# A change to a kernel

A Trainium2 kernel in raw Bass for eight cores. Each change is traced through the code before it is run; then its result is given, and at the end why.

## The inputs

From the reference program:

~~~python
D_MODEL = 1024
BATCH = 8
SEQ = 2048
DEPTH = 4
FOX_HEAD_DIM = 64
FOX_WIDTH = D_MODEL // 2
N_FOX_HEADS = FOX_WIDTH // FOX_HEAD_DIM
CONV_WIDTH = D_MODEL // 2
CONV_KERNEL = 3
N_MEM_HEADS = 4
MEM_HEAD_DIM = 128
MEM_WIDTH = N_MEM_HEADS * MEM_HEAD_DIM
MEM_TOKENS = 256
D_FF = -(-(8 * D_MODEL) // (3 * 256)) * 256
Q_BLOCK = 128
EPS = 1e-6
IN_SPLITS = (FOX_WIDTH, FOX_WIDTH, FOX_WIDTH, N_FOX_HEADS, CONV_WIDTH, CONV_WIDTH, CONV_WIDTH, D_MODEL, D_MODEL)
IN_WIDTH = sum(IN_SPLITS)
kernel_name = "fox_shortconv_gated_hybrid"
def setup_inputs(seed: int = 0) -> dict:
    key = jax.random.key(seed)
    ks = jax.random.split(key, 24)
    L, D = DEPTH, D_MODEL
    def w(k, shape, fan_in):
        return jax.random.normal(k, shape, jnp.float32) * (fan_in ** -0.5)
    def gain(k, shape):
        return 1.0 + 0.05 * jax.random.normal(k, shape, jnp.float32)
    return {
        "x": jax.random.normal(ks[0], (BATCH, SEQ, D), jnp.float32),
        "mem": jax.random.normal(ks[1], (BATCH, MEM_TOKENS, D), jnp.float32),
        "norm_mix": gain(ks[2], (L, D)),
        "w_in": w(ks[3], (L, D, IN_WIDTH), D),
        "b_f": 2.0 + 0.5 * jax.random.normal(ks[4], (L, N_FOX_HEADS), jnp.float32),
        "q_gain": gain(ks[5], (L, FOX_HEAD_DIM)),
        "k_gain": gain(ks[6], (L, FOX_HEAD_DIM)),
        "conv_w": w(ks[7], (L, CONV_KERNEL, CONV_WIDTH), CONV_KERNEL),
        "w_up_a": w(ks[8], (L, FOX_WIDTH, D), FOX_WIDTH),
        "w_up_b": w(ks[9], (L, CONV_WIDTH, D), CONV_WIDTH),
        "w_o": w(ks[10], (L, D, D), 2 * D),
        "norm_mem_q": gain(ks[11], (L, D)),
        "norm_mem_kv": gain(ks[12], (L, D)),
        "w_cq": w(ks[13], (L, D, MEM_WIDTH), D),
        "w_ckv": w(ks[14], (L, D, 2 * MEM_WIDTH), D),
        "cq_gain": gain(ks[15], (L, MEM_HEAD_DIM)),
        "ck_gain": gain(ks[16], (L, MEM_HEAD_DIM)),
        "w_co": w(ks[17], (L, MEM_WIDTH, D), MEM_WIDTH),
        "norm_ffn": gain(ks[18], (L, D)),
        "w_gu": w(ks[19], (L, D, 2 * D_FF), D),
        "w_down": w(ks[20], (L, D_FF, D), D_FF),
    }
~~~

## The kernel

This version passes the check below. Parts that the changes do not touch are left out, as marked.

~~~python
import numpy as np
# ... lines 2 to 8 stand in the diff
F32 = mybir.dt.float32
BF16 = mybir.dt.bfloat16
AF = mybir.ActivationFunctionType
ALU = mybir.AluOpType
D = 1024
T = 2048
DEPTH = 4
# ... lines 16 to 23 left out
PV_N = 196
# ... lines 25 to 36 left out
        for pr in range(4):
# ... lines 38 to 40 left out
def _host_pvec(inp):
    pv = np.zeros((128, PV_N), np.float32)
# ... lines 43 to 60 left out
def _host_panels(inp):
    w_in, ck = _rows(inp["w_in"], 8), _rows(inp["w_ckv"], 8)
# ... lines 63 to 66 left out
    out = {
        "qkv": [cols(w_in, [i * 512 + p * 128 for i in range(3)], 128) for p in range(4)],
        "conv": [cols(w_in, [1544 + i * 512 + c * 128 for i in range(3)], 128) for c in range(4)],
        "gate": [np.concatenate([cols(w_in, [3080 + m * 128, 4104 + m * 128], 128), cols(uab, [m * 128, D + m * 128], 128)],
# ... lines 71 to 73 left out
        "ck": [cols(ck, [n * 256], 256) for n in range(2)],
        "cv": [cols(ck, [512 + n * 256], 256) for n in range(2)],
        "co": [cols(co, [n * 512], 512) for n in range(2)],
        "gu": [cols(gu, [c * 128, DFF + c * 128], 128) for c in range(22)],
# ... lines 78 to 84 stand in the diff
        self.nc, self.es = nc, es
        self.sems, self.n, self.count_at = {}, {}, {}
    def mark(self, name, *key, by=1):
        if name not in self.sems:
            self.sems[name] = self.es.enter_context(self.nc.semaphore("s_" + name))
        self.n[name] = self.n.get(name, 0) + by
        self.count_at[(name,) + key] = self.n[name]
        return self.sems[name], by
    def restart(self):
        self.n = {}
class Inst:
    def then_inc(self, sem, by):
        return self
# ... lines 98 to 102 left out
class Queue:
    def __init__(self, e, points):
        self.e, self.points, self.counting, self.come = e, points, isinstance(e, Counting), {}
    def wait_ge(self, name, *key):
        if self.counting:
            return
        v = self.points.count_at[(name,) + key]
        if self.come.get(name, 0) < v:
            self.e.wait_ge(self.points.sems[name], v)
            self.come[name] = v
    def free(self, place):
        for point in place[1]:
            self.wait_ge(*point)
        return place[0]
# ... lines 117 to 132 stand in the diff
    l: int
    a: tuple
    r: dict
class Weights:
    def __init__(self, add, order):
        self.add, self.order, self.next = add, order, 0
        self.busy, self.free_at = [False] * NW, [None] * NW
        self.cursor, self.at, self.used = 0, {}, []
    def pump(self):
        while self.next < len(self.order):
# ... lines 143 to 147 left out
            before = []
# ... lines 149 to 156 left out
    def need(self, l, what, *a):
        key = (l, what) + a
        if key not in self.used:
            self.used.append(key)
        if not self.order:
            return 0
        assert key in self.at, ("no place for a panel before its use", key, self.busy, self.order[self.next])
        return self.at[key]
    def release(self, point, l, what, *a):
        if not self.order:
            return
        s = self.at[(l, what) + a]
        for q in range(s, s + PANELS[what][2]):
            self.busy[q], self.free_at[q] = False, point
        self.pump()
def plan(order=()):
    out = []
    bank_free = {}
    def add(kind, l, a, **res):
        out.append(Unit(kind, l, a, res))
    W = Weights(add, order)
# ... lines 178 to 228 stand in the diff
        for m in range(8):
            proj(l, 0, m, tb, W.need(l, "wo", m // 2, tb // 2), b6)
            if tb % 2 == 1 and m % 2 == 1:
                W.release(("pe_out", l, 0, m, tb), l, "wo", m // 2, tb // 2)
    def co(l, tb, m0, m1):
        for m in range(m0, m1):
            proj(l, 1, m, tb, W.need(l, "co", m // 4, tb // 2), b6)
            if tb % 2 == 1 and m % 4 == 3:
                W.release(("pe_out", l, 1, m, tb), l, "co", m // 4, tb // 2)
    def down(l, part, tbs, again):
        for mp in range(4):
            w = W.need(l, "down", part * 4 + mp, again)
            for m in (2 * mp, 2 * mp + 1):
                for tb in tbs:
                    proj(l, 2 + part, m, tb, w, b8)
            W.release(("pe_out", l, 2 + part, m, tb), l, "down", part * 4 + mp, again)
            yield
    def ffn(l, c, tb, again, last):
        add("ffn", l, (c, tb), w=W.need(l, "gu", c, again), Bg=b8.take(("act_silu", l, c, tb)),
            Bu=b8.take(("dve_act", l, c, tb)), t=tmp.take(("dve_act", l, c, tb)))
        if last:
# ... lines 250 to 268 stand in the diff
    def cqs(l, half):
        for n in range(half * 8, half * 8 + 9):
            if n < half * 8 + 8:
                h = n % 4
                add("mq1", l, (n,), w=W.need(l, "cq", h // 2, half), B=b6.take(("dve_mq", l, n)), q=sq.take(("pe_mqst", l, n)))
                if n % 8 == 5 or n % 8 == 7:
                    W.release(("pe_mq", l, n), l, "cq", h // 2, half)
# ... lines 276 to 281 left out
    def steps(l, half, others):
# ... lines 283 to 288 left out
        for _ in others:
            pass
    def run(pieces, n=1):
        for _ in range(n):
            next(pieces, None)
    W.pump()
    for tb in range(4):
# ... lines 296 to 378 stand in the diff
                for tb in (2 * half, 2 * half + 1):
                    add("gate", l, (m, tb), w=w, Bga=b6.take(("act_ga", l, m, tb)), Bua=b6.take(("dve_ma", l, m, tb)),
                        Bgb=b6.take(("act_gb", l, m, tb)), Bub=b6.take(("dve_mb", l, m, tb)),
                        ta=tmp.take(("dve_merge", l, m, tb)), tb=tmp.take(("dve_merge", l, m, tb)))
                    if tb % 2 == 1:
                        W.release(("pe_ub", l, m, tb), l, "gate", m, half)
                    yield
        kv = memkv(l)
        for n, _ in enumerate(gates_of(0)):
            if n >= 2:
                run(kv)
        for _ in kv:
# ... lines 391 to 443 left out
        for _ in e:
# ... lines 445 to 451 left out
        for _ in down(l, 0, (0, 1, 2, 3), 0):
# ... lines 453 to 456 left out
        for _ in down(l, 1, (0, 1), 0):
# ... lines 458 to 466 left out
        for _ in d:
# ... lines 468 to 470 left out
    if not order:
        return plan(tuple(W.used))
    return out
def build():
    nc = bass.Bass("TRN2", target_bir_lowering=False)
    x_d = nc.dram_tensor("x", [4, 128, 8, 512], F32, kind="ExternalInput").ap()
# ... lines 477 to 483 stand in the diff
    with ExitStack() as es:
        def sb(name, shape, dt):
            return es.enter_context(nc.sbuf_tensor(name, shape, dt))
        hT = sb("hT", [128, 8, T], F32)
        uT = sb("uT", [128, 8, T], BF16)
        KV = sb("KV", [128, 24576], BF16)
        WS = sb("WS", [128, NW * 1024], BF16)
        tmp = sb("tmp", [128, 4, 512], F32)
        PT = sb("PT", [128, 4, 2, 512], BF16)
        PS = sb("PS", [128, 2, 2, 512], BF16)
        sq = sb("sq", [128, 2, 512], BF16)
# ... lines 495 to 506 stand in the diff
        K = [KV[:, s * 2048:(s + 1) * 2048] for s in range(2)]
        V = [KV[:, 4096 + s * 2048:4096 + (s + 1) * 2048].rearrange("p (i c) -> p i c", c=128) for s in range(2)]
        MERGED = KV[:, 0:8192].rearrange("p (c t) -> p c t", c=8)
        QA = KV[:, 8192:16384].rearrange("p (c t) -> p c t", c=4)
        COUT = KV[:, 16384:24576].rearrange("p (c t) -> p c t", c=4)
        ACTT = KV[:, 0:22528].rearrange("p (c t) -> p c t", c=11)
        XBf = XB[:, :, :].rearrange("p a b -> p (a b)").bitcast(BF16)
        KMT = XBf[:, 0:1024].rearrange("p (h t) -> p h t", h=4)
# ... lines 515 to 520 stand in the diff
            return slice(tb * 512, (tb + 1) * 512)
        def panel(w, cols, off, kc, n):
            return WS[:, w * 1024:w * 1024 + cols].rearrange("p (k n) -> p k n", k=kc)[:, :, off:off + n]
        pts = Points(nc, es)
        mark = pts.mark
        units = plan()
        loads, qbank = {}, {}
        LAST = (3, 3, 7)
        def tensor_program(pe):
            def proj(b, wv, rhs, nk, u_of, *done):
# ... lines 531 to 534 left out
                i.then_inc(*mark(*done))
            def loaded(w):
                pe.wait_ge(f"dma_w{w}", *loads[w])
            for u in units:
# ... lines 539 to 541 left out
                elif k == "norm_b":
                    w, tb = a
                    b = pe.free(r["B"])
                    for n in range(4):
                        pe.wait_ge("dve_nsum", l, w, tb, n // 2)
                        i = pe.e.matmul(ps[:, b, :], lhsT=ONESD, rhs=PT[:, normp[(l, w, tb)][n // 2 * 2], n % 2, :], start=n == 0,
                                        stop=n == 3)
                    i.then_inc(*mark("pe_nst", l, w, tb))
# ... lines 550 to 559 stand in the diff
                    b = pe.free(r["B"])
                    loaded(r["w"])
                    proj(b, panel(r["w"], 3072, which * 128, 8, 128), lambda c: uT[:, c, tbs(tb)], 8, (l, 0, tb), "pe_qk", l, *a)
                elif k == "qk_b":
                    b = pe.free(r["B"])
                    pe.wait_ge("act_qsq", l, *a)
                    pe.e.matmul(ps[:, b, :], lhsT=BD64, rhs=sq[:, qsq[(l,) + a], :], start=True,
                                stop=True).then_inc(*mark("pe_qst", l, *a))
                elif k == "v":
# ... lines 569 to 578 left out
                    i.then_inc(*mark("pe_v", l, pr, g))
                elif k == "score":
                    pr, j, ii = a
                    for w in (0, 1):
                        pe.wait_ge("dve_qk", l, pr, j, w)
# ... lines 584 to 587 left out
                    for n in range(2):
                        i = 2 * ii + n
                        c0 = 128 * max(i - 4 * j, 0)
                        b = pe.free(r["B"][n])
                        for hh in range(2):
                            h = slice(64 * hh, 64 * hh + 64)
                            pe.e.matmul(ps[:, b + hh, c0:512], lhsT=K[pr % 2][h, i * 128:(i + 1) * 128],
                                        rhs=QA[h, pr, j * 512 + c0:(j + 1) * 512], start=True, stop=False)
                    for n in range(2):
                        c0 = 128 * max(2 * ii + n - 4 * j, 0)
                        for hh in range(2):
                            g = slice(64 * n + 32 * hh, 64 * n + 32 * hh + 32)
                            i = pe.e.matmul(ps[:, r["B"][n][0] + hh, c0:512], lhsT=L[g, pr, ii, :],
                                            rhs=R[g, j * 512 + c0:(j + 1) * 512], start=False, stop=True, tile_position=(64 * n + 32 * hh, 0))
# ... lines 602 to 613 stand in the diff
                        c0 = 128 * max(i - 4 * j, 0)
                        pe.wait_ge("dve_v", l, pr, i // 4)
                        if diag:
                            pe.wait_ge("pool_mask", l, *a, n)
                        else:
# ... lines 619 to 626 stand in the diff
                    elif diag:
                        c0 = 128 * (2 * ii - 4 * j)
                        parts = [(PT[:, p[0], :, :], c0, c0 + 128), (PS[:, s, :, :], c0 + 128, 512)]
                    if s is not None:
                        pe.wait_ge("dve_ps", l, *a)
# ... lines 632 to 640 stand in the diff
                    loaded(r["w"])
                    proj(b, panel(r["w"], 3072, (256, 0, 128)[n], 8, 128), lambda kk: uT[:, kk, tbs(tb)], 8, (l, 0, tb),
                         "pe_conv", l, *a)
                elif k == "gate":
# ... lines 645 to 647 left out
                    for bank, c0, k0, nk, src, done in (("Bga", 0, 0, 8, uT, "pe_ga"), ("Bua", 0, 8, 4, QA, "pe_ua"),
                                                        ("Bgb", 128, 0, 8, uT, "pe_gb"), ("Bub", 128, 8, 4, COUT, "pe_ub")):
                        b = pe.free(r[bank])
                        if src is QA:
                            pe.wait_ge("dve_fin", l, 3, tb)
                        elif src is COUT:
                            pe.wait_ge("dve_cout", l, 3, tb)
                        proj(b, wv[:, k0:k0 + nk, c0:c0 + 128], lambda kk: src[:, kk, tbs(tb)], nk, None, done, l, m, tb)
                elif k == "out":
# ... lines 657 to 659 left out
                    if o == 0:
                        pe.wait_ge("dve_merge", l, 7, tb)
                        wv, src, sl = panel(r["w"], 2048, m % 2 * 128, 8, 128), MERGED, tbs(tb % 2)
                    elif o == 1:
                        pe.wait_ge("dve_mo", l, tb * 4 + 3)
                        wv, src, sl = panel(r["w"], 2048, m % 4 * 128, 4, 128), COUT, tbs(tb)
                    else:
                        pe.wait_ge("dve_act", l, PARTS[o - 2][0] + 10, tb)
                        wv, src, sl = panel(r["w"], 2816, m % 2 * 128, 11, 128), ACTT, tbs(tb)
# ... lines 669 to 684 left out
                elif k == "memk_b":
# ... lines 686 to 688 left out
                    pe.e.matmul(ps[:, b, 0:256], lhsT=ONES128, rhs=sq[:, qsq[(l, h)], 0:256], start=True,
                                stop=True).then_inc(*mark("pe_mkst", l, h))
                elif k == "memv":
                    vh, i = a
# ... lines 693 to 698 left out
                    m.then_inc(*mark("pe_mv", l, vh, i))
# ... lines 700 to 711 left out
                elif k == "mq3":
# ... lines 713 to 716 left out
                    pe.wait_ge("dve_mk", l, h)
# ... lines 718 to 721 left out
                elif k == "mq4":
# ... lines 723 to 727 left out
                    pe.wait_ge("act_mv", l, 1, 1)
# ... lines 729 to 733 left out
                    pe.e.matmul(ps[:, b, :], lhsT=ONE1, rhs=PS[:, s, 0, :], start=True, stop=True).then_inc(*mark("pe_mo", l, n))
# ... lines 735 to 740 left out
        def scalar_program(act):
            def fn(out, in_, func, *done, **kw):
                act.e.activation(out=out, in_=in_, func=func, **kw).then_inc(*mark(*done))
# ... lines 744 to 748 left out
            for u in units:
# ... lines 750 to 767 left out
                elif k == "f":
                    tb, = a
                    t = tmp[0:8, act.free(r["t"]), :]
                    act.wait_ge("pe_f", l, tb)
                    fn(t, ps[0:8, r["B"][0], :], AF.Exp, "act_fe", l, tb, bias=pv2[0:8, 8 + l:9 + l], scale=-1.0)
                    act.wait_ge("act_fe", l, tb)
                    fn(t, t, AF.Ln, "act_fl", l, tb, bias=pv2[0:8, 13:14], scale=1.0)
# ... lines 775 to 781 stand in the diff
                    t = act.free(r["t"])
                    act.wait_ge("pe_qst", l, *a)
                    rsqrt(tmp[:, t, :], r["B"][0], 512, "act_qrs", l, *a)
# ... lines 785 to 801 stand in the diff
                elif k == "conv" and a[2] == 0:
                    c, tb, _ = a
                    g = act.free(r["g"])
                    act.wait_ge("pe_conv", l, *a)
                    fn(tmp[:, g, :], ps[:, r["B"][0], :], AF.Copy, "act_cc", l, c, tb)
# ... lines 807 to 825 left out
                elif k == "memk_b":
                    h, = a
                    t = act.free(r["t"])
                    act.wait_ge("pe_mkst", l, h)
                    rsqrt(tmp[:, t, 0:256], r["B"][0], 256, "act_mk", l, h)
                elif k == "memv":
                    vh, i = a
                    act.wait_ge("dve_cout", l, 3, 3)
                    act.wait_ge("pe_mv", l, vh, i)
# ... lines 835 to 866 left out
        def vector_program(dve):
# ... lines 868 to 877 left out
            for u in units:
                k, l, a, r = u.kind, u.l, u.a, u.r
                if k == "norm_a":
                    w, tb = a
                    p = [q[0] for q in r["p"]]
                    for n in range(2):
                        dve.wait_ge("act_nsq", l, w, tb, 2 * n + 1)
                        dve.e.tensor_tensor(out=PT[:, p[2 * n], :, :], in0=PT[:, p[2 * n], :, :], in1=PT[:, p[2 * n + 1], :, :],
                                            op=ALU.add).then_inc(*mark("dve_nsum", l, w, tb, n))
# ... lines 887 to 900 left out
                elif k == "f":
                    tb, = a
                    t, c = tmp[0:8, r["t"][0], :], tmp[0:8, dve.free(r["c"]), :]
# ... lines 904 to 906 left out
                    dve.e.tensor_tensor_scan(out=c, data0=t, data1=t, initial=0.0 if tb == 0 else sm[0:8, tb - 1:tb],
                                             op0=ALU.add, op1=ALU.max).then_inc(*mark("dve_scan", l, tb))
                    dve.wait_ge("dve_scan", l, tb)
# ... lines 910 to 919 stand in the diff
                        if n < 2:
# ... lines 921 to 926 stand in the diff
                        dve.wait_ge("pe_out", l - 1, 3, 7, 3)
                    if which == 1 and pr > 1:
# ... lines 929 to 935 stand in the diff
                    pr, g = a
                    if l:
                        dve.wait_ge("pe_out", l - 1, 3, 7, 3)
                    if pr > 1:
                        dve.wait_ge("pe_pv", l, pr - 2, 3, 7)
# ... lines 941 to 947 stand in the diff
                    c0 = 128 * (2 * ii + 1 - 4 * j) if diag else 0
                    dve.wait_ge("pool_mask" if diag else "act_exp", l, *a, 1)
                    dve.e.tensor_tensor(out=PS[:, s, :, c0:512], in0=PT[:, p[0], :, c0:512], in1=PT[:, p[1], :, c0:512],
                                        op=ALU.add).then_inc(*mark("dve_ps", l, *a))
                elif k == "fin":
                    pr, j = a
                    dve.wait_ge("act_fin", l, *a)
                    dve.e.tensor_tensor(out=QA[:, pr, tbs(j)], in0=ps[:, 4, :], in1=tmp[:, r["t"][0], :],
                                        op=ALU.mult).then_inc(*mark("dve_fin", l, *a))
                elif k == "conv":
                    c, tb, n = a
                    w0, w1, w2 = (pcol(PV_CONV + (l * 3 + i) * 4 + c) for i in range(3))
                    if n == 1:
                        x, before = r["x"]
# ... lines 962 to 966 left out
                        else:
                            dve.wait_ge("dve_cz", l, c, tb - 1)
                            dve.e.tensor_copy(out=XB[:, x, 0:2], in_=XB[:, before, 512:514]).then_inc(*mark("dve_xb0", l, c, tb))
                        dve.wait_ge("act_cc", l, c, tb)
                        dve.wait_ge("pe_conv", l, *a)
                        dve.e.tensor_tensor(out=XB[:, x, 2:514], in0=ps[:, r["B"][0], :], in1=tmp[:, r["g"][0], :],
                                            op=ALU.mult).then_inc(*mark("dve_cz", l, c, tb))
                        y = tmp[:, dve.free(r["y"]), :]
                        dve.wait_ge("dve_xb0", l, c, tb)
                        dve.wait_ge("dve_cz", l, c, tb)
# ... lines 977 to 979 left out
                        dve.e.scalar_tensor_tensor(out=y, in0=XB[:, x, 1:513], scalar=w1, in1=y, op0=ALU.mult,
                                                   op1=ALU.add).then_inc(*mark("dve_y", l, c, tb, 1))
                        dve.wait_ge("dve_y", l, c, tb, 1)
                        dve.e.scalar_tensor_tensor(out=y, in0=XB[:, x, 2:514], scalar=w2, in1=y, op0=ALU.mult,
                                                   op1=ALU.add).then_inc(*mark("dve_y", l, c, tb, 2))
                    elif n == 2:
                        dve.wait_ge("dve_y", l, c, tb, 2)
                        dve.wait_ge("pe_conv", l, *a)
                        dve.e.tensor_tensor(out=COUT[:, c, tbs(tb)], in0=ps[:, r["B"][0], :], in1=tmp[:, r["y"][0], :],
                                            op=ALU.mult).then_inc(*mark("dve_cout", l, c, tb))
                elif k == "gate":
# ... lines 991 to 998 left out
                    if tb < 2:
                        dve.wait_ge("pe_pv", l, *LAST)
# ... lines 1001 to 1004 left out
                    dve.e.tensor_tensor(out=MERGED[:, m, tbs(tb % 2)], in0=ta, in1=tb_,
                                        op=ALU.add).then_inc(*mark("dve_merge", l, m, tb))
                elif k == "out":
# ... lines 1008 to 1011 left out
                    dve.e.tensor_tensor(out=hT[:, m, tbs(tb)], in0=ps[:, r["B"][0], :], in1=hT[:, m, tbs(tb)],
                                        op=ALU.add).then_inc(*mark("dve_res", l, o, m, tb))
# ... lines 1014 to 1022 left out
                elif k == "memk_b":
                    h, = a
                    dve.wait_ge("act_mk", l, h)
                    dve.e.scalar_tensor_tensor(out=KMT[:, h, :], in0=ps[:, qbank[(l, h)], 0:256], scalar=pcol(PV_CKG + l),
                                               in1=tmp[:, r["t"][0], 0:256], op0=ALU.mult, op1=ALU.mult).then_inc(*mark("dve_mk", l, h))
                elif k == "mq2":
# ... lines 1029 to 1032 left out
                    dve.e.scalar_tensor_tensor(out=QA[:, h, tbs(tb)], in0=ps[:, qbank[(l, "m", n)], :], scalar=pv2[:, 4 + l:5 + l],
                                               in1=tmp[:, r["t"][0], :], op0=ALU.mult, op1=ALU.mult).then_inc(*mark("dve_mq", l, n))
                elif k == "mq3":
# ... lines 1036 to 1038 left out
                    dve.e.tensor_tensor(out=PS[:, s, 0, :], in0=PT[:, p, 0, :], in1=PT[:, p, 1, :],
                                        op=ALU.add).then_inc(*mark("dve_mps", l, n))
# ... lines 1041 to 1044 left out
                    dve.e.tensor_tensor(out=COUT[:, h, tbs(tb)], in0=ps[:, r["Bo"][0], :], in1=tmp[:, r["t"][0], :],
                                        op=ALU.mult).then_inc(*mark("dve_mo", l, n))
                elif k == "ffn":
# ... lines 1048 to 1054 left out
                    if 8 <= c < 11:
                        dve.wait_ge("pe_out", l, 1, 7, 3)
                    if c >= 11:
                        dve.wait_ge("pe_out", l, 2, 7, tb)
# ... lines 1059 to 1078 stand in the diff
                            c0 = 128 * (2 * ii + n - 4 * j)
                            pm = PT[:, ptile[(l,) + a][n], :, c0:c0 + 128]
                            pool.wait_ge("act_exp", l, *a, n)
                            pool.e.affine_select(out=pm, in_=pm, pattern=[[0, 2], [1, 128]], compare_op=ALU.is_ge, fill=0.0,
                                                 base=0, channel_multiplier=-1).then_inc(*mark("pool_mask", l, *a, n))
        def sync_program(sp):
            for dst, src in ((cbf, cbf_d), (pv, pv_d)):
                sp.e.dma_start(out=dst[:, :], in_=src[:, :]).then_inc(*mark("sp_const", by=16))
            for u in units:
# ... lines 1088 to 1100 stand in the diff
                    sp.wait_ge("dve_L")
                    sp.wait_ge("dve_R")
                    for g in range(4):
                        rows = ct_d[l].rearrange("h t n -> (h t) n")
                        sp.e.dma_start(out=R[32 * g:32 * g + 24, tbs(tb)], in_=rows[:, tbs(tb)]).then_inc(*mark(f"sp_lr{tb}", l, by=16))
                        for pr in range(4):
                            keys = ct_d[l, 2 * pr + g % 2, :, tbs(tb)].rearrange("t (i two s) -> t i two s", two=2, s=128)
# ... lines 1108 to 1114 stand in the diff
                    o, m, tb = a
# ... lines 1116 to 1122 stand in the diff
        pts.restart()
        block = es.enter_context(nc.Block())
        block.sync(lambda e: sync_program(Queue(e, pts)))
# ... lines 1126 to 1149 left out
~~~

## The check

Each version is built for the chip and then run in the instruction-level simulator with its race detector on. The run must end, and the outputs must be finite and agree with the reference within bounds. A version can fail by a data race, a semaphore race, a deadlock, NaN or inf, wrong values, a read of memory that it has not written, or a refusal by the build. The simulator fills memory that was never written with NaN and refuses most reads of bytes that still belong to an earlier tile. The race detector takes semaphore waits and drains, with what follows from them, as order. Queue order serves between TensorE's matmuls and transposes, except in the row-tile case below; on another engine it does not order a compute instruction's write after an earlier compute instruction's read, whatever the distance. It also counts as data races, when nothing orders them, two engines on one PSUM bank and 32-partition quadrant, reads included; two matmuls from different row tiles of one tiling mode into one bank and quadrant; and two Pool instructions in which different Q7 cores both read or both write the same 16 partitions, the cores being counted from each operand's start partition. A wait on an engine's compute instruction covers its earlier compute instructions. Most reads of SBUF or PSUM bytes last written under another tensor's name are refused, padding included.

## Change 1, to the kernel above

~~~diff
--- before.py
+++ after.py
@@ -2,7 +2,6 @@
 import ml_dtypes
 from contextlib import ExitStack
 from dataclasses import dataclass
-from itertools import islice
 import concourse.bass as bass
 import concourse.mybir as mybir
 from concourse.bass_utils import run_bass_kernel_spmd
@@ -78,7 +77,7 @@
         "down": [cols(dn[:, :, c0:c0 + n, :], [mp * 256], 256) for c0, n in PARTS for mp in range(4)],
     }
     out = {k: np.ascontiguousarray(np.stack(v, axis=1), dtype=np.float32) for k, v in out.items()}
-    out["wf"] = np.ascontiguousarray(w_in[..., 1536:1544].reshape(DEPTH, 128, 64), dtype=np.float32)
+    out["wf"] = np.ascontiguousarray(w_in[..., 1536:1544].transpose(1, 0, 2, 3).reshape(128, DEPTH * 64), dtype=np.float32)
     return out
 class Points:
     def __init__(self, nc, es):
@@ -117,16 +116,15 @@
 class Ring:
     def __init__(self, places, freed=None):
         self.places, self.i, self.freed = places, 0, {} if freed is None else freed
-    def take(self, free_at):
+    def take(self, *free_at):
         p = self.places[self.i % len(self.places)]
         self.i += 1
         parts = p if isinstance(p, tuple) else (p,)
         before = []
         for q in parts:
-            if q in self.freed and self.freed[q] not in before:
-                before.append(self.freed[q])
+            before += [point for point in self.freed.get(q, ()) if point not in before]
             self.freed[q] = free_at
-        return (parts[0] if isinstance(p, tuple) else p), before
+        return parts[0], before
 @dataclass
 class Unit:
     kind: str
@@ -178,51 +176,59 @@
     b8 = Ring(list(range(8)), bank_free)
     b6 = Ring(list(range(6)), bank_free)
     mpair = Ring([(6, 7)], bank_free)
+    mkv = Ring([6, 7], bank_free)
     spair = Ring([(0, 1), (2, 3)], bank_free)
-    qx, yx = Ring([6], bank_free), Ring([7], bank_free)
-    proj_x, proj_y = [b8], [b8]
+    xy = Ring([6, 7], bank_free)
+    pj = [b8]
     obank, dbank = Ring([4], bank_free), Ring([5], bank_free)
-    tmp, sq, pt, psum, xb = Ring([0, 1, 2, 3]), Ring([0, 1]), Ring([0, 1, 2, 3]), Ring([0, 1]), Ring([0, 1])
+    tiles = {}
+    tmp, tr, tg, ty = Ring([0, 1, 2, 3], tiles), Ring([0, 1], tiles), Ring([2], tiles), Ring([3], tiles)
+    sq, pt, psum, xb, raw = Ring([0, 1]), Ring([0, 1, 2, 3]), Ring([0, 1]), Ring([0, 1]), Ring([0, 1])
     def norm_a(l, w, tb):
         add("norm_a", l, (w, tb), p=[pt.take(("pe_nst", l, w, tb)) for _ in range(4)])
     def norm_b(l, w, tb, banks):
         add("norm_b", l, (w, tb), B=banks.take(("act_rl", l, w, tb)), t=tmp.take(("dve_u", l, w, tb, 7)))
     def f(l, tb):
-        add("f", l, (tb,), B=proj_y[0].take(("act_fe", l, tb)), t=tmp.take(("dve_scan", l, tb)), c=tmp.take(("dve_ct", l, tb)))
+        add("f", l, (tb,), B=pj[0].take(("act_fe", l, tb)), t=tmp.take(("dve_scan", l, tb)), c=tmp.take(("dve_ct", l, tb)),
+            s=[psum.take((f"sp_ct{tb}", l)) for _ in range(2)])
     def qk_a(l, pr, tb, which):
-        add("qk_a", l, (pr, tb, which), w=W.need(l, "qkv", pr), B=proj_x[0].take(("dve_qk", l, pr, tb, which)),
-            q=sq.take(("pe_qst", l, pr, tb, which)))
+        add("qk_a", l, (pr, tb, which), w=W.need(l, "qkv", pr), B=pj[0].take(("act_qsq", l, pr, tb, which), ("dve_raw", l, pr, tb, which)),
+            q=sq.take(("pe_qst", l, pr, tb, which)), x=raw.take(("dve_qk", l, pr, tb, which)))
         if (tb, which) == (3, 1):
             W.release(("pe_qk", l, pr, 3, 1), l, "qkv", pr)
     def qk_b(l, pr, tb, which):
-        add("qk_b", l, (pr, tb, which), B=proj_y[0].take(("act_qrsl", l, pr, tb, which)),
-            t=tmp.take(("dve_qk", l, pr, tb, which)))
+        add("qk_b", l, (pr, tb, which), B=pj[0].take(("act_qrsl", l, pr, tb, which)),
+            t=tr.take(("dve_qk", l, pr, tb, which)))
     def v(l, pr, g):
-        add("v", l, (pr, g), w=W.need(l, "qkv", pr), B=proj_y[0].take(("dve_v", l, pr, g)))
+        add("v", l, (pr, g), w=W.need(l, "qkv", pr), B=pj[0].take(("dve_v", l, pr, g)))
     gs = {}
     def conv(l, c, tb, n):
         w = W.need(l, "conv", c)
         if n == 0:
-            gs[0] = tmp.take(("dve_cz", l, c, tb))
-            add("conv", l, (c, tb, n), w=w, B=proj_y[0].take(("act_cc", l, c, tb)), g=gs[0])
+            gs[0] = tg.take(("dve_cz", l, c, tb))
+            add("conv", l, (c, tb, n), w=w, B=pj[0].take(("act_cc", l, c, tb)), g=gs[0])
         elif n == 1:
-            gs[1], x = tmp.take(("dve_cout", l, c, tb)), xb.take(None)[0]
-            add("conv", l, (c, tb, n), w=w, B=proj_y[0].take(("dve_cz", l, c, tb)), g=gs[0], y=gs[1], x=(x, 1 - x))
+            gs[1], x = ty.take(("dve_cout", l, c, tb)), xb.take()[0]
+            add("conv", l, (c, tb, n), w=w, B=pj[0].take(("dve_cz", l, c, tb)), g=gs[0], y=gs[1], x=(x, 1 - x))
         else:
-            add("conv", l, (c, tb, n), w=w, B=proj_y[0].take(("dve_cout", l, c, tb)), y=gs[1])
+            add("conv", l, (c, tb, n), w=w, B=pj[0].take(("dve_cout", l, c, tb)), y=gs[1])
             if tb == 3:
                 W.release(("pe_conv", l, c, 3, 2), l, "conv", c)
     def score(l, pr, j, ii):
         add("score", l, (pr, j, ii), B=[spair.take(("act_exp", l, pr, j, ii, n)) for n in range(2)],
-            p=[pt.take(("pe_pv", l, pr, j, ii)) for _ in range(2)],
-            s=psum.take(("pe_pv", l, pr, j, ii)) if j or ii else None)
+            p=[pt.take(("pe_sum" if ii >= 2 * j else "pe_pv", l, pr, j, ii), *([("dve_ps", l, pr, j, ii)] if j or ii else []))
+               for _ in range(2)])
+    def exp1(l, pr, j, ii):
+        add("exp1", l, (pr, j, ii), s=psum.take(("pe_sum", l, pr, j, ii)) if j or ii else None)
     ob = {}
     def pv(l, pr, j, ii):
         if ii == 0:
             ob[0], ob[1] = obank.take(("dve_fin", l, pr, j)), dbank.take(("act_finl", l, pr, j))
-        add("pv", l, (pr, j, ii), Bo=ob[0], Bd=ob[1])
-        if ii == 2 * j + 1:
-            add("fin", l, (pr, j), t=tmp.take(("dve_fin", l, pr, j)))
+        add("pv", l, (pr, j, ii), B=ob[0])
+    def sums(l, pr, j, ii):
+        add("sum", l, (pr, j, ii), B=ob[1])
+    def fin(l, pr, j):
+        add("fin", l, (pr, j), t=tr.take(("dve_fin", l, pr, j)))
     def proj(l, o, m, tb, w, banks):
         add("out", l, (o, m, tb), w=w, B=banks.take(("dve_res", l, o, m, tb)))
     def wo(l, tb):
@@ -250,19 +256,19 @@
             W.release(("pe_ffn", l, c, tb), l, "gu", c, again)
     def memkv(l):
         if l == 0:
-            add("memr", l, (), B=b6.take(("act_memrl",)))
+            add("memr", l, (), B=mkv.take(("act_memrl",)))
         add("memn", l, (), p=[pt.take(("dve_memnt", l)) for _ in range(4)], s=[psum.take(("pe_mv", l, 1, 1)) for _ in range(2)])
         yield
         for h in range(4):
-            add("memk_a", l, (h,), w=W.need(l, "ck", h // 2), B=b6.take(("dve_mk", l, h)), q=sq.take(("pe_mkst", l, h)))
+            add("memk_a", l, (h,), w=W.need(l, "ck", h // 2), B=mkv.take(("dve_mk", l, h)), q=sq.take(("pe_mkst", l, h)))
             if h % 2:
                 W.release(("pe_mk", l, h), l, "ck", h // 2)
             yield
-            add("memk_b", l, (h,), B=b6.take(("act_mkl", l, h)), t=tmp.take(("dve_mk", l, h)))
+            add("memk_b", l, (h,), B=mkv.take(("act_mkl", l, h)), t=tmp.take(("dve_mk", l, h)))
             yield
         for vh in range(2):
             for i in range(2):
-                add("memv", l, (vh, i), w=W.need(l, "cv", vh), B=b6.take(("act_mv", l, vh, i)))
+                add("memv", l, (vh, i), w=W.need(l, "cv", vh), B=mkv.take(("act_mv", l, vh, i)))
                 if i:
                     W.release(("pe_mv", l, vh, i), l, "cv", vh)
                 yield
@@ -296,83 +302,80 @@
         add("xload", 0, (tb,))
     for l in range(DEPTH):
         add("first", l, ())
-        def qkv(pr, tb, between=()):
-            between = iter(between)
+        def qkv(pr, tb):
             for w in (0, 1):
-                yield 8, lambda w=w: qk_a(l, pr, tb, w)
-                yield from islice(between, 1)
-                yield 1, lambda w=w: qk_b(l, pr, tb, w)
-                if w == 0:
-                    yield 8, lambda: v(l, pr, tb)
-            yield from between
+                qk_a(l, pr, tb, w)
+            v(l, pr, tb)
+            for w in (0, 1):
+                qk_b(l, pr, tb, w)
         def convs(c, tb):
             for n in range(3):
-                yield 8, lambda n=n: conv(l, c, tb, n)
-        def do(pieces):
-            for _, piece in pieces:
-                piece()
+                conv(l, c, tb, n)
         if l == 0:
             norm_a(l, 0, 0)
             norm_b(l, 0, 0, b8)
             f(l, 0)
-            do(qkv(0, 0))
+            qkv(0, 0)
             norm_a(l, 0, 1)
-            do(convs(0, 0))
+            convs(0, 0)
             norm_b(l, 0, 1, b8)
             f(l, 1)
-            do(qkv(0, 1))
+            qkv(0, 1)
             norm_a(l, 0, 2)
-            do(convs(0, 1))
+            convs(0, 1)
             norm_b(l, 0, 2, b8)
             norm_a(l, 0, 3)
         else:
+            qkv(0, 0)
             f(l, 0)
-            f(l, 1)
-            do(qkv(0, 0))
             norm_b(l, 0, 2, b8)
             norm_a(l, 0, 3)
-            do(qkv(0, 1))
-            do(convs(0, 0))
-            do(convs(0, 1))
+            qkv(0, 1)
+            f(l, 1)
+            convs(0, 0)
+            convs(0, 1)
         norm_b(l, 0, 3, b8)
+        qkv(0, 2)
         f(l, 2)
-        do(qkv(0, 2))
+        qkv(0, 3)
         f(l, 3)
-        proj_x[0], proj_y[0] = qx, yx
-        todo = []
-        rest = [(c, tb) for c in range(4) for tb in range(4)][2:]
+        pj[0] = xy
+        rest = [(c, tb, n) for c in range(4) for tb in range(4) for n in range(3)][6:]
+        def pieces(pr):
+            for n in range(20):
+                tb, d = n // 5, n % 5
+                if pr == 3 or d > 2:
+                    if pr < 3 and d == 3:
+                        qk_b(l, pr + 1, tb, 1)
+                    if rest:
+                        conv(l, *rest.pop(0))
+                elif d == 1:
+                    qk_b(l, pr + 1, tb, 0)
+                    v(l, pr + 1, tb)
+                else:
+                    qk_a(l, pr + 1, tb, d // 2)
+                yield
+        late, unsummed = [], []
+        def values():
+            pr, j, ii = late.pop(0)
+            pv(l, pr, j, ii)
+            unsummed.append((pr, j, ii))
+            while len(unsummed) > (0 if ii >= 2 * j else 1):
+                sums(l, *unsummed.pop(0))
+            if ii == 2 * j + 1:
+                fin(l, pr, j)
         for pr in range(4):
-            other = []
-            for _ in range((2, 3, 3, 6)[pr]):
-                other += convs(*rest.pop(0))
-            work = list(qkv(0, 3, other[:1])) if pr == 0 else []
-            other = other[len(work) and 1:]
-            if pr < 3:
-                for tb in range(4):
-                    work += qkv(pr + 1, tb, other[:2])
-                    other = other[2:]
-            todo.append(work + other)
-        late = []
-        for pr in range(4):
-            work = todo[pr]
-            slots, done, n = sum(s for s, _ in work), 0, 0
-            def some_work(upto):
-                nonlocal done
-                while work and done < slots * upto / 20:
-                    s, piece = work.pop(0)
-                    piece()
-                    done += s
+            ahead = pieces(pr)
             for j in range(4):
                 for ii in range(2 * j + 2):
+                    next(ahead)
                     score(l, pr, j, ii)
                     late.append((pr, j, ii))
-                    n += 1
-                    some_work(n - 0.5)
                     if len(late) > 1:
-                        pv(l, *late.pop(0))
-                    some_work(n)
-        proj_x[0], proj_y[0] = b8, b8
-        pv(l, *late.pop(0))
+                        values()
+                    exp1(l, pr, j, ii)
+        values()
+        pj[0] = b8
         def gates_of(half):
             for m in range(8):
                 w = W.need(l, "gate", m, half)
@@ -477,7 +480,7 @@
     mem_d = nc.dram_tensor("mem", [128, 8 * MEMT], F32, kind="ExternalInput").ap()
     cbf_d = nc.dram_tensor("cbf", [128, 516], BF16, kind="ExternalInput").ap()
     pv_d = nc.dram_tensor("pvec", [128, PV_N], F32, kind="ExternalInput").ap()
-    wf_d = nc.dram_tensor("wf", [DEPTH, 128, 64], F32, kind="ExternalInput").ap()
+    wf_d = nc.dram_tensor("wf", [128, DEPTH * 64], F32, kind="ExternalInput").ap()
     W = {n: nc.dram_tensor(n, [DEPTH, k, 128, c], F32, kind="ExternalInput").ap() for n, (k, c, _) in PANELS.items()}
     out_d = nc.dram_tensor("out", [8, 4, 128, 512], F32, kind="ExternalOutput").ap()
     ct_d = nc.dram_tensor("ct", [DEPTH, 8, 3, T], BF16).ap()
@@ -495,12 +498,12 @@
         L = sb("L", [128, 4, 8, 128], BF16)
         R = sb("R", [128, T], BF16)
         XB = sb("XB", [128, 2, 514], F32)
-        ct3 = sb("ct3", [128, 3, 512], BF16)
+        raw = sb("raw", [128, 2, 512], F32)
         rmem = sb("rmem", [128, MEMT], F32)
         cbf = sb("cbf_s", [128, 516], BF16)
         pv = sb("pv_s", [128, PV_N], F32)
         pv2 = sb("pv2_s", [128, 16], F32)
-        wf = sb("wf_s", [128, 8, 8], BF16)
+        wf = sb("wf_s", [128, DEPTH, 8, 8], BF16)
         sm = sb("small", [128, 4], F32)
         ps = es.enter_context(nc.psum_tensor("ps", [128, 8, 512], F32))
         BD64, ONES128, ONESD, ONE1 = (cbf[:, 128 * i:128 * i + 128] for i in range(4))
@@ -515,6 +518,7 @@
         VM = XBf[:, 1024:2048].rearrange("p (i c) -> p i c", i=2)
         MRAW = PT[:, :, :, :].rearrange("p a b c -> p (a b c)").bitcast(F32).rearrange("p (k t) -> p k t", k=8)
         MEMNT = PS[:, :, :, :].rearrange("p a b c -> p (a b c)").rearrange("p (k t) -> p k t", k=8)
+        ct3 = PS[:, :, :, :].rearrange("p a b c -> p (a b) c")
         def pcol(c):
             return pv[:, c:c + 1]
         def tbs(tb):
@@ -550,10 +554,10 @@
                 elif k == "f":
                     tb, = a
                     b = pe.free(r["B"])
-                    pe.wait_ge("dma_wf", l)
+                    pe.wait_ge("dma_wf")
                     for c in range(8):
                         pe.wait_ge("dve_u", l, 0, tb, c)
-                        i = pe.e.matmul(ps[0:8, b, :], lhsT=wf[:, c, :], rhs=uT[:, c, tbs(tb)], start=c == 0, stop=c == 7)
+                        i = pe.e.matmul(ps[0:8, b, :], lhsT=wf[:, l, c, :], rhs=uT[:, c, tbs(tb)], start=c == 0, stop=c == 7)
                     i.then_inc(*mark("pe_f", l, tb))
                 elif k == "qk_a":
                     pr, tb, which = a
@@ -602,12 +606,11 @@
                         i.then_inc(*mark("pe_s", l, *a, n))
                 elif k == "pv":
                     pr, j, ii = a
-                    bo, bd = r["Bo"][0], r["Bd"][0]
+                    b = r["B"][0]
                     if ii == 0:
-                        pe.free(r["Bo"])
-                        pe.free(r["Bd"])
+                        pe.free(r["B"])
                     diag = ii >= 2 * j
-                    p, s = ptile[(l,) + a], pstile[(l,) + a]
+                    p = ptile[(l,) + a]
                     end = ii == 2 * j + 1
                     for n in range(2):
                         i = 2 * ii + n
@@ -619,8 +622,17 @@
                             pe.wait_ge("act_exp", l, *a, n)
                         for hh in range(2):
                             h = slice(64 * hh, 64 * hh + 64)
-                            pe.e.matmul(ps[h, bo, c0:512], lhsT=V[pr % 2][:, i, h], rhs=PT[:, p[n], hh, c0:512], start=i == 0,
-                                        stop=end and n == 1)
+                            m = pe.e.matmul(ps[h, b, c0:512], lhsT=V[pr % 2][:, i, h], rhs=PT[:, p[n], hh, c0:512], start=i == 0,
+                                            stop=end and n == 1)
+                    m.then_inc(*mark("pe_pv", l, *a))
+                elif k == "sum":
+                    pr, j, ii = a
+                    b = r["B"][0]
+                    if ii == 0:
+                        pe.free(r["B"])
+                    diag = ii >= 2 * j
+                    p, s = ptile[(l,) + a], pstile[(l,) + a]
+                    end = ii == 2 * j + 1
                     parts = [(PS[:, s, :, :], 0, 512)]
                     if s is None:
                         parts = [(PT[:, p[0], :, :], 0, 512), (PT[:, p[1], :, :], 128, 512)]
@@ -632,9 +644,9 @@
                     for n, (src, c0, c1) in enumerate(parts):
                         for hh in range(2):
                             h = slice(64 * hh, 64 * hh + 64)
-                            i = pe.e.matmul(ps[h, bd, c0:c1], lhsT=ONE1[:, 0:64], rhs=src[:, hh, c0:c1], start=ii == 0 and n == 0,
+                            i = pe.e.matmul(ps[h, b, c0:c1], lhsT=ONE1[:, 0:64], rhs=src[:, hh, c0:c1], start=ii == 0 and n == 0,
                                             stop=end and n == len(parts) - 1)
-                    i.then_inc(*mark("pe_pv", l, *a))
+                    i.then_inc(*mark("pe_sum", l, *a))
                 elif k == "conv":
                     c, tb, n = a
                     b = pe.free(r["B"])
@@ -775,7 +787,6 @@
                 elif k == "qk_a":
                     q = act.free(r["q"])
                     qsq[(l,) + a] = q
-                    qbank[(l,) + a] = r["B"][0]
                     act.wait_ge("pe_qk", l, *a)
                     fn(sq[:, q, :], ps[:, r["B"][0], :], AF.Square, "act_qsq", l, *a)
                 elif k == "qk_b":
@@ -785,17 +796,23 @@
                 elif k == "score":
                     pr, j, ii = a
                     ptile[(l,) + a] = [p[0] for p in r["p"]]
+                    sbank[(l,) + a] = r["B"][1][0]
+                    p, b = act.free(r["p"][0]), r["B"][0][0]
+                    act.free(r["p"][1])
+                    c0 = 128 * max(2 * ii - 4 * j, 0)
+                    act.wait_ge("pe_s", l, *a, 0)
+                    fn(PT[:, p, :, c0:512], ps[:, b:b + 2, c0:512], AF.Exp, "act_exp", l, *a, 0)
+                elif k == "exp1":
+                    pr, j, ii = a
                     pstile[(l,) + a] = None if r["s"] is None else r["s"][0]
-                    for n in range(2):
-                        p = act.free(r["p"][n])
-                        b = r["B"][n][0]
-                        c0 = 128 * max(2 * ii + n - 4 * j, 0)
-                        act.wait_ge("pe_s", l, *a, n)
-                        fn(PT[:, p, :, c0:512], ps[:, b:b + 2, c0:512], AF.Exp, "act_exp", l, *a, n)
+                    p, b = ptile[(l,) + a][1], sbank[(l,) + a]
+                    c0 = 128 * max(2 * ii + 1 - 4 * j, 0)
+                    act.wait_ge("pe_s", l, *a, 1)
+                    fn(PT[:, p, :, c0:512], ps[:, b:b + 2, c0:512], AF.Exp, "act_exp", l, *a, 1)
                 elif k == "fin":
                     pr, j = a
                     t = act.free(r["t"])
-                    act.wait_ge("pe_pv", l, pr, j, 2 * j + 1)
+                    act.wait_ge("pe_sum", l, pr, j, 2 * j + 1)
                     fn(tmp[:, t, :], ps[:, 5, :], AF.Ln, "act_finl", l, *a)
                     act.wait_ge("act_finl", l, *a)
                     fn(tmp[:, t, :], tmp[:, t, :], AF.Exp, "act_fin", l, *a, scale=-1.0)
@@ -910,10 +927,8 @@
                     if tb < 3:
                         dve.e.tensor_copy(out=sm[0:8, tb:tb + 1], in_=c[:, 511:512]).then_inc(*mark("dve_carry", l, tb))
                         dve.wait_ge("dve_carry", l, tb)
-                    if tb:
-                        dve.wait_ge(f"sp_ct{tb - 1}", l)
-                    elif l:
-                        dve.wait_ge("sp_ct3", l - 1)
+                    for s in r["s"]:
+                        dve.free(s)
                     for n in range(3):
                         dve.e.tensor_copy(out=ct3[0:8, n, :], in_=c).then_inc(
                             *(mark("dve_ct", l, tb) if n == 2 else mark("dve_ctn", l, tb, n)))
@@ -921,6 +936,10 @@
                             dve.wait_ge("dve_ctn", l, tb, n)
                             dve.e.tensor_tensor(out=c, in0=c, in1=ct3[0:8, n, :], op=ALU.subtract).then_inc(*mark("dve_cf", l, tb, n))
                             dve.wait_ge("dve_cf", l, tb, n)
+                elif k == "qk_a":
+                    rtile[(l,) + a] = dve.free(r["x"])
+                    dve.wait_ge("pe_qk", l, *a)
+                    dve.e.tensor_copy(out=raw[:, r["x"][0], :], in_=ps[:, r["B"][0], :]).then_inc(*mark("dve_raw", l, *a))
                 elif k == "qk_b":
                     pr, tb, which = a
                     if l:
@@ -929,7 +948,8 @@
                         dve.wait_ge("pe_s", l, pr - 2, 3, 7, 1)
                     dst = QA[:, pr, tbs(tb)] if which == 0 else K[pr % 2][:, tbs(tb)]
                     dve.wait_ge("act_qrs", l, *a)
-                    dve.e.scalar_tensor_tensor(out=dst, in0=ps[:, qbank[(l,) + a], :],
+                    dve.wait_ge("dve_raw", l, *a)
+                    dve.e.scalar_tensor_tensor(out=dst, in0=raw[:, rtile[(l,) + a], :],
                                                scalar=pv2[:, l:l + 1] if which == 0 else pcol(PV_KG + l),
                                                in1=tmp[:, r["t"][0], :], op0=ALU.mult, op1=ALU.mult).then_inc(*mark("dve_qk", l, *a))
                 elif k == "v":
@@ -941,7 +961,7 @@
                     dve.wait_ge("pe_v", l, pr, g)
                     dve.e.tensor_copy(out=V[pr % 2][:, 4 * g:4 * g + 4, :],
                                       in_=ps[:, r["B"][0], :].rearrange("p (a b) -> p a b", b=128)).then_inc(*mark("dve_v", l, pr, g))
-                elif k == "score" and r["s"] is not None:
+                elif k == "exp1" and r["s"] is not None:
                     pr, j, ii = a
                     p, s = ptile[(l,) + a], dve.free(r["s"])
                     diag = ii >= 2 * j
@@ -1059,20 +1079,18 @@
                     dve.e.tensor_tensor(out=ACTT[:, c % 11, tbs(tb)], in0=ps[:, r["Bu"][0], :], in1=tmp[:, r["t"][0], :],
                                         op=ALU.mult).then_inc(*mark("dve_act", l, c, tb))
         def gpsimd_program(pool):
+            pool.e.dma_start(out=wf[:, :, :, :].rearrange("p l k n -> p (l k n)"), in_=wf_d[:, :]).then_inc(*mark("dma_wf", by=16))
+            pool.wait_ge("sp_x02")
             for u in units:
                 k, l, a, r = u.kind, u.l, u.a, u.r
-                if k == "first":
-                    if l:
-                        pool.wait_ge("pe_f", l - 1, 3)
-                    pool.e.dma_start(out=wf[:, :, :].rearrange("p k n -> p (k n)"), in_=wf_d[l]).then_inc(*mark("dma_wf", l, by=16))
-                elif k == "load":
+                if k == "load":
                     w, before = r["w"]
                     for point in before:
                         pool.wait_ge(*point)
                     cols = PANELS[a[0]][1]
                     pool.e.dma_start(out=WS[:, w * 1024:w * 1024 + cols], in_=W[a[0]][l, a[1]], max_dma_last_dim=2048
                                      ).then_inc(*mark(f"dma_w{w}", l, *a, by=16))
-                elif k == "score":
+                elif k == "exp1":
                     pr, j, ii = a
                     if ii >= 2 * j:
                         for n in range(2):
@@ -1088,13 +1106,15 @@
                 k, l, a, r = u.kind, u.l, u.a, u.r
                 if k == "xload":
                     tb, = a
+                    if tb in (1, 2):
+                        sp.wait_ge(f"dma_w{(0, 3)[tb - 1]}", 0, ("qkv", "conv")[tb - 1], 0)
                     for q in range(4):
                         sp.e.dma_start(out=hT[:, 2 * q:2 * q + 2, tbs(tb)], in_=x_d[tb, :, 2 * q:2 * q + 2, :]
                                        ).then_inc(*mark(f"sp_x{tb}{q}", by=16))
                 elif k == "f":
                     tb, = a
                     sp.wait_ge("dve_ct", l, tb)
-                    sp.e.dma_start(out=ct_d[l, :, :, tbs(tb)], in_=ct3[0:8, :, :]).then_inc(*mark(f"sp_ct{tb}", l, by=16))
+                    sp.e.dma_start(out=ct_d[l, :, :, tbs(tb)], in_=ct3[0:8, 0:3, :]).then_inc(*mark(f"sp_ct{tb}", l, by=16))
                     sp.wait_ge(f"sp_ct{tb}", l)
                     if l:
                         sp.wait_ge("pe_s", l - 1, *LAST, 1)
@@ -1108,7 +1128,7 @@
                             sp.e.dma_start(out=L[32 * g + 24:32 * g + 27, pr, 2 * tb:2 * tb + 2, :], in_=keys[:, :, g // 2, :]
                                            ).then_inc(*mark(f"sp_lr{tb}", l, by=16))
                 elif k == "memr" or (k == "memn" and l):
-                    sp.wait_ge("pe_pv", l, *LAST)
+                    sp.wait_ge("pe_sum", l, *LAST)
                     sp.e.dma_start(out=PT[:, :, :, :].rearrange("p a b c -> p (a b c)").bitcast(F32), in_=mem_d[:, :]
                                    ).then_inc(*mark("sp_mem", l, by=16))
                 elif k == "out" and l == DEPTH - 1 and a[0] == 3:
@@ -1116,7 +1136,7 @@
                     sp.wait_ge("dve_res", l, o, m, tb)
                     sp.e.dma_start(out=out_d[m, tb], in_=hT[:, m, tbs(tb)]).then_inc(*mark("sp_out", l, m, tb, by=16))
             sp.wait_ge("sp_out", DEPTH - 1, 7, 3)
-        qsq, ptile, pstile, mtile, normp = {}, {}, {}, {}, {}
+        qsq, ptile, pstile, mtile, normp, sbank, rtile = {}, {}, {}, {}, {}, {}, {}
         programs = (sync_program, scalar_program, gpsimd_program, vector_program, tensor_program)
         for program in programs:
             program(Queue(Counting(), pts))
~~~

### Trace

1. The hunks, in order.
- Imports: `islice` goes. Host: `wf` becomes [128, 256].
- `Ring.take(*free_at)`: tuples of free points.
- `plan` rings: `mkv` and `xy` on banks 6 and 7, `pj`, `tr`/`tg`/`ty` over the `tmp` tiles, `raw` with two slots.
- `f`: takes both `psum` slots. `qk_a`: bank with two free points plus a `raw` slot. `score` loses its PS slot to `exp1`; `pv` splits into `pv`, `sum`, `fin`.
- `memkv`: banks 6 and 7. The schedule in `plan` is rewritten.
- Buffers: `ct3` becomes a view of PS, `raw` [128,2,512] F32 is new, `wf` holds all layers.
- TensorE: `dma_wf` without a key, `pe_pv` and `pe_sum` separate.
- ScalarE: `score` does exp 0, `exp1` does exp 1, `fin` waits `pe_sum`.
- VectorE: `f` waits ring points, a new `qk_a` copies PSUM to `raw`, `qk_b` reads `raw`, the PS sum moves to `exp1`.
- Pool: one `wf` load, a wait on `sp_x02`, masks at `exp1`. Sync: x loads wait on panels, memory load waits `pe_sum`.

2. Host `wf`. The old reshape (DEPTH,128,64) fixes the slice as [4,128,8,8]; `transpose(1, 0, 2, 3)` gives [128,4,8,8], then 256 columns. The SBUF tile is [128, DEPTH, 8, 8], flattened `p (l k n)`, and TensorE reads `wf[:, l, c, :]`. The orders match. The DMA casts F32 to BF16 from the Pool queue, the engine that may cast. `mark("dma_wf", by=16)` and `pe.wait_ge("dma_wf")` share the key ("dma_wf",). Closed.

3. Can the start deadlock? Pool waits `sp_x02`, which is xload tb 0, q 2 (`f"sp_x{tb}{q}"`). Sync issues all of tb 0 without a new wait. For tb 1 it waits `dma_w0` with key (0,"qkv",0), and for tb 2 `dma_w3` with (0,"conv",0). The first panels used are qkv 0 and then conv 0; qkv is 3072 columns wide, three 1024-column slots, so slots 0 and 3 follow from a cursor at 0. The body of `pump` is left out. Pool loads those panels after x tb 0, so no cycle appears.

4. `Ring.take`. `self.freed.get(q, ())` yields tuples, and `free` waits on every point. `xb.take()` stores an empty tuple, harmless. `return parts[0], before` gives an integer bank or the first of a pair, as `ps[:, b:b + 2, ...]` wants.

5. Piece counts. `rest` has 48 - 6 = 42 conv pieces. `pieces(pr)` runs 20 times, equal to the 2+4+6+8 scores. For pr 0 to 2 it pops at d = 3 and 4, eight each, 24 in all; pr 3 offers 20 more. 44 cover 42, so all convs are emitted. Each pair gets qk_a, qk_b+v, qk_a, qk_b per tb, complete.

6. Attention slots. Let k be a score number. Iteration k+1 issues score k+1, then pv(k), with sums up to k-1 (or k on a diagonal block), then exp1(k+1). Score k+2 reuses the PT tiles of k and waits `pe_pv`(k) or `pe_sum`(k), plus `dve_ps`(k) if `j or ii` holds for k. A non-diagonal sum reads PS only, a diagonal one reads PT, so the chosen point covers the last TensorE read. exp1(k+2) takes the PS slot of k; `values()` just before it has issued sum(k), since two pending entries exceed one. At the last ii of each j `unsummed` empties, so `ob[1]` is replaced only afterwards. No cycle is visible: pv(k) waits only on exp1(k) and its masks, all earlier in unit order.

7. `fin` on ScalarE stands before exp1 of the next score and waits `pe_sum` of the finished block. TensorE reaches that sum after score k+1, whose banks need exponentials no later than exp1(k). That closes too.

8. `ct3` on PS. It is the same tensor name, viewed [128,4,512]; slots 0 to 2 are written by VectorE and the DMA reads `ct3[0:8, 0:3, :]`. `f` frees both PS slots, and each later taker waits `sp_ct{tb}`. f(0,1) therefore waits for the store of f(0,0). No unwritten bytes are read.

9. SBUF. Growth is 4096 - 3072 + 384 = 1408 bytes. The named tiles sum to 193,912 bytes per partition with MEMT 256, plus 2048·NW. NW is left out, so the total cannot be formed. With nine slots it is 212,344 against about 212,800; ten would overflow. This remains a doubt only.

10. `qk_a` bank use, first trip (l=0, pr=0, tb=0, which=0). TensorE writes `ps[:, b, :]` and marks `pe_qk`. ScalarE does `act.wait_ge("pe_qk", l, *a)` and then `fn(sq[:, q, :], ps[:, r["B"][0], :], AF.Square, "act_qsq", l, *a)`. VectorE does `dve.wait_ge("pe_qk", l, *a)` and then `dve.e.tensor_copy(out=raw[:, r["x"][0], :], in_=ps[:, r["B"][0], :])`. Both read the same bank on all 128 partitions. Does anything order the two reads?
- VectorE's only other wait there is `dve.free(r["x"])`, empty on the first trip and later an older `dve_qk`. It covers at most an older Square, never this one.
- ScalarE's other wait is `act.free(q)`, empty on the first trip and later an older `pe_qst` or `pe_mqst`.
- The two free points `act_qsq` and `dve_raw` are waited by TensorE when the bank is reused, after both reads.
- `qk_b` on VectorE waits `act_qrs`, but it comes after the copy in queue order.
So the reads are unordered, and both are released by the same increment. The Trainium skill (PSUM) states that two engines on one bank and quadrant at once raise the collision error, ScalarE read with VectorE read included. The check counts reads as well.

11. Was this so before? The old DVE read of that bank stood in `qk_b`, behind `act_qrs`, which needs `pe_qst`, which needs `act_qsq`; the order was complete. Moving the copy to `qk_a` removed that chain. A middle trip (l=1, pr=2, tb=1, bank 6 or 7) has the same two waits and no more, and the last trip likewise.

12. Remaining spots. `memkv` on banks 6 and 7 shares `bank_free`, so earlier users are waited on. `fin` reads bank 5 on ScalarE and bank 4 on VectorE, different banks. `sp.wait_ge("pe_sum", l, *LAST)` follows the last pv in TensorE order, so the PT overwrite by the memory load is covered. `tr`, `tg` and `ty` share the `tiles` dictionary with `tmp`, so handovers carry their points.

13. Weighing. The ScalarE Square and the VectorE copy on one PSUM bank are unordered at the very first `qk_a`, on every schedule. The SBUF total is only a doubt that hangs on an unseen constant. No deadlock or stale read was found. The forecast is a data race by PSUM bank conflict in layer 0.

Verdict before the run: it fails with a data race (chance of passing: 4 in 100).

### Result

The version failed with a data race.

~~~text
PsumBankConflict: PSUM bank conflict (core 0): DVE READ(ps) and the earlier Activation READ(ps) both use PSUM bank 2, partitions 0-31, and nothing orders them: the earlier instruction is Activation instruction #9 and engine DVE is only synchronized with Activation instructions through #8.
Prior Instruction I-532 : ACT Activation out=[dt.bfloat16@sq_set:[[1024, 128], [1, 512]]] in=[dt.float32@ps_set+1024:[[4096, 128], [1, 512]], 0, 1, 0] func=ActivationFunctionType.Square  update:S[s_act_qsq]++1
Current Instruction I-8404 : DVE TensorCopy out=[dt.float32@raw_set:[[1024, 128], [1, 512]]] in=[dt.float32@ps_set+1024:[[4096, 128], [1, 512]]]  update:S[s_dve_raw]++1
~~~

## Trying a fix

Step 10 of the trace found this fault: the `Square` is Activation instruction #9, the DVE `TensorCopy` into `raw` is I-8404, both read bank 2, and DVE is synchronized through #8 only. The copy has to wait for `act_qsq`, which also carries `pe_qk`.

~~~diff
--- before.py
+++ after.py
@@ -939,5 +939,5 @@
                 elif k == "qk_a":
                     rtile[(l,) + a] = dve.free(r["x"])
-                    dve.wait_ge("pe_qk", l, *a)
+                    dve.wait_ge("act_qsq", l, *a)
                     dve.e.tensor_copy(out=raw[:, r["x"][0], :], in_=ps[:, r["B"][0], :]).then_inc(*mark("dve_raw", l, *a))
                 elif k == "qk_b":
~~~

The `Square` waits for `pe_qk`, so `act_qsq` orders the copy after both the matmuls and the other read, in every layer. ScalarE needs only an older `pe_qst` or `pe_mqst` for the `sq` slot, so no cycle shows, and no count or space changes. Later PT, PS, `raw` and bank handovers recount as ordered. What remains is a second fault in left-out lines that this early stop hid. Chance of passing: 88 in 100.

The patched version gave wrong values.

~~~text
output 0 (8, 2048, 1024): relative error 1.190e-01 (under 2e-2 is asked for); farthest at (7, 1865, 125): 1.559005856513977 for -1.3827435970306396
~~~

### A second try, on top of the first

The run shows the first fault gone; wrong values that it hid now appear, relative error 1.190e-01 against 2e-2, with no race reported. In `qkv`, change 1 emits both `qk_a` before `v`. `qk_a` at `(tb, which) == (3, 1)` releases the qkv panel, and `release` calls `self.pump()`, which likely emits a load into the freed slots. Then `v(l, 0, 3)` still gets the old slot from `W.need`, while TensorE's `loaded(w)` follows `loads[w]`, by then likely the new panel. V of pair 0 for the last 512 keys is thus made with other weights, in full semaphore order. Position 1865 lies in that block. A repair must emit `v` before the releasing `qk_a`, as `pieces` does. Releasing in `v` instead would be too early there.

~~~diff
--- before.py
+++ after.py
@@ -304,7 +304,7 @@
         add("first", l, ())
         def qkv(pr, tb):
-            for w in (0, 1):
-                qk_a(l, pr, tb, w)
+            qk_a(l, pr, tb, 0)
             v(l, pr, tb)
+            qk_a(l, pr, tb, 1)
             for w in (0, 1):
                 qk_b(l, pr, tb, w)
~~~

The panel's last reader is again the unit that releases it, so `v` finds its own weights in every layer. Both `qk_b` units still follow both `qk_a`, and the numbers of banks, `raw` and `sq` slots taken stay the same. The load moves one unit later, ahead of any panel need. The conv, gate and memory releases printed stand at their last use. A further value fault in left-out lines is the remaining risk. Chance of passing: 92 in 100.

The patched version passed the check.

The pass confirms that emitting `v` before the releasing `qk_a` cures the wrong values; the patched version was not run on a chip. The reload by the unprinted `pump` stays a guess. Try 1's copy "has to wait for `act_qsq`" is too strong: the Square could wait for the copy instead. Its remaining fault "in left-out lines" stood in the printed `qkv`. Try 2's "must emit `v` before the releasing `qk_a`" is too strong as well: `qkv` could instead release the panel after `v`, with a point that covers both.

## Why change 1 failed

The deciding rule for the race comes from the check's text: two engines on one PSUM bank and quadrant need an order, reads included. Free points such as `act_qsq` and `dve_raw` bind the bank's next writer, not its two readers against each other. Before the change, VectorE's wait for `act_qrs` in `qk_b` gave that order.

The second fault has its own rule, from `Weights`: a panel may be released only once the last unit that reads it has been emitted, with a point that covers that unit, because `release` marks its slots free and calls `pump` at once. The point that it hands on covers TensorE's work up to that unit and nothing emitted later. The old `qkv` yielded `v` before the second `qk_a`, so the release at `(3, 1)` was the last use.

A chip could be harmed by the race too where the two reads overlap in time: the Trainium skill (PSUM) measured ScalarE reads against VectorE reads raising the collision error and mostly returning wrong data.

The trace in hindsight. Step 10 decided the first result, and step 11 found the lost chain. False: step 6, "pv(k) waits only on exp1(k) and its masks"; `pv` also waits `dve_v`, the first exponential and, at `ii == 0`, its bank. Also false there, without harm, is "exp1(k+2) takes the PS slot of k" where a pair begins: the first score of a pair takes no PS slot, so in pairs 1 to 3 the next two `exp1` units that take one get the slots used three scores earlier, whose sums are already issued. Step 5's order, given for each pair, is false for pair 0: `qkv` emitted both `qk_a`, then `v`, then both `qk_b`.

Missed: through that order `W.release` at `(3, 1)` came before `v(l, 0, 3)`. The race stopped the first run before this fault could show, and the run of try 1 then gave wrong values.

Step 3's slots 0 and 3 rested on the left-out `pump`, and step 9's total on unseen `NW`. Step 9's 1408 and 193,912 recount correctly. The patched version's pass, with the same tiles, settles the space doubt and step 3's start.

To carry over. When a change moves a PSUM read to an earlier unit, look for a wait between the engines that now read that bank after the same increment. When it reorders units, check that a panel's release still follows its last reader.
